# A change to a kernel

A Trainium2 kernel in raw Bass. Each change is traced through the code before it is run; then its result is given, and at the end why.

## The inputs

From the reference program:

~~~python
D_MODEL = 1024
BATCH = 1
SEQ = 512
DEPTH = 1
CHUNK = 64
EPS = 1e-6
GMLP_BLOCK = 128
GMLP_GROUPS = 4
GMLP_GROUP_DIM = 128
GMLP_WIDTH = GMLP_GROUPS * GMLP_GROUP_DIM
HG_HEADS = 8
HG_DK = 128
HG_DV = D_MODEL // HG_HEADS
HG_WIDTH = HG_HEADS * HG_DK
HG_VWIDTH = HG_HEADS * HG_DV
N_BRANCH = 2
D_FF = 4 * D_MODEL
IN_SPLITS = (GMLP_WIDTH, GMLP_WIDTH, HG_WIDTH, HG_WIDTH, HG_VWIDTH, HG_VWIDTH, D_MODEL, D_MODEL)
IN_COLS = sum(IN_SPLITS)
DEPTH_2 = 2
N_EVEN = (DEPTH_2 + 1) // 2
N_ODD = DEPTH_2 // 2
D_FF_2 = 2816
N_MOD = 9
ATT_HEADS = 4
ATT_QK_DIM = 64
ATT_V_DIM = 2 * ATT_QK_DIM
QK_COLS = ATT_HEADS * 2 * ATT_QK_DIM
ATT_WIDTH = ATT_HEADS * ATT_V_DIM
Q_BLOCK = 128
POOL_WINDOWS = (2, 4, 8, 16)
POOL_GROUPS = len(POOL_WINDOWS)
POOL_WIDTH = D_MODEL // 2
POOL_GROUP_DIM = POOL_WIDTH // POOL_GROUPS
AB_IN_WIDTH = 2 * QK_COLS + ATT_WIDTH + POOL_WIDTH
MIX_WIDTH = ATT_WIDTH + POOL_WIDTH
CONV_WIDTH = D_MODEL
CONV_K = 3
_drawn_inputs = setup_inputs
def setup_inputs(seed=0):
    out = dict(first_inputs(seed))
    for name, value in second_inputs(seed + 1).items():
        if name != "x":
            out[name + "_2"] = value
    return out
def setup_inputs(seed=0):
    import zlib
    import numpy as np
    out = dict(_drawn_inputs(seed))
    spreads = {}
    factors = {'gmlp_ln_g': 2.988,
     'gmlp_ln_b': 7.623,
     'hg_norm_g': 2.676,
     'qk_norm_g_2': 8.0,
     'lambda_q1_2': 64.0,
     'lambda_k1_2': 200.0,
     'lambda_q2_2': 4.299,
     'lambda_k2_2': 2.82,
     'subln_g_2': 2.913}
    for name, (base, spread) in spreads.items():
        noise = np.random.default_rng([zlib.crc32(name.encode()), seed]).standard_normal(out[name].shape)
        drawn = base * np.exp(spread * noise) if base else spread * noise
        out[name] = __import__('jax').numpy.asarray(drawn.astype(out[name].dtype))
    for name, factor in factors.items():
        out[name] = (out[name] * factor).astype(out[name].dtype)
    return out
~~~

## The kernel

This version passes the check below. Parts that the changes do not touch are left out, as marked.

~~~python
from contextlib import ExitStack
import concourse.bass as bass
from concourse import mybir
F32 = mybir.dt.float32
F32R = mybir.dt.float32r
I32 = mybir.dt.int32
U8 = mybir.dt.uint8
ALU = mybir.AluOpType
ACT = mybir.ActivationFunctionType
AX = mybir.AxisListType
ds = bass.ds
P = 128
EPS = 1e-6
class Steps:
    def __init__(self, sem, names, reps=1, base=0):
        self.sem, self.names, self.base, self.per = sem, list(names), base, len(names)
        assert len(set(self.names)) == self.per
        self.end = base + reps * self.per
        self.place = {n: k for k, n in enumerate(self.names)}
        self.cursor = 0
    def one(self, name):
        assert self.names[self.cursor % self.per] == name, (name, self.names[self.cursor % self.per])
        self.cursor += 1
        return 1
    def after(self, name, i=0):
        k = self.base + self.place[name] + 1
        return k + i * self.per if isinstance(i, int) else i * self.per + k
    def before(self, i=0):
        return self.base + i * self.per if isinstance(i, int) else i * self.per + self.base
# ... lines 30 to 37 left out
):
    _, S, D = x.shape
    DK = D // P
    NT = S // P
    PAN = 2 * P
    UNIT = DK * PAN
    GW = gmlp_ln_g.shape[1]
# ... lines 45 to 47 left out
    PAIRS = D // PAN
# ... lines 49 to 65 left out
    GROUPS = []
# ... lines 67 to 70 left out
    U_FFN = {}
    U_AB = U_ABO = U_C = U_CO = 0
    for l in range(2):
        for j in range(2):
# ... lines 75 to 79 left out
            for g, n in enumerate(GROUPS):
                U_FFN[l, j, g] = u
# ... lines 82 to 87 stand in the diff
        def sb(name, shape, dt, offset=None):
            size = {F32: 4, F32R: 4, I32: 4, U8: 1}[dt]
            for n in shape[1:]:
                size *= n
            if offset is None:
# ... lines 93 to 95 left out
        def sem(name):
            return ctx.enter_context(nc.semaphore(name))
        xT = sb("xT", [P, DK, S], F32)
        w_raw = sb("w_raw", [P, 2, UNIT], F32)
        w_hi = sb("w_hi", [P, 2, UNIT], F32R)
        w_lo = sb("w_lo", [P, 2, UNIT], F32R)
        a_hi = sb("a_hi", [P, DK, S], F32R)
        a_lo = sb("a_lo", [P, DK, S], F32R)
# ... lines 104 to 106 left out
        sq = sb("sq", [P, 2, S], F32)
        stats = sb("stats", [P, 2, S], F32)
        ssq, rstd = stats[:, 0, :], stats[:, 1, :]
        nt_place = cursor[0]
        nt = sb("nt", [P, 2, S], F32)
        ev = sb("ev", [P, 2, 2 * S], F32)
        hid = sb("hid", [P, 2 * S], F32)
# ... lines 114 to 129 left out
        small = sb("small", [P, 64], F32)
# ... lines 131 to 134 left out
        def ar(name, shape, dt, kb):
            return sb(name, shape, dt, arena + int(kb * KB))
# ... lines 137 to 140 left out
        b_hi = ar("b_hi", [P, DK, S], F32R, 48)
        b_lo = ar("b_lo", [P, DK, S], F32R, 64)
# ... lines 143 to 159 left out
        def level_scores(v):
            if v >= LAST:
                both = pm[:, :, 0:2 * DIAG].rearrange("p b (t n) -> p b t n", n=DIAG)
                return both[:, :, :, 0:P] if v == LV else both[:, :, :, P:DIAG]
            return pm[:, (v + 2) % 4, :].rearrange("p (t n) -> p t n", n=P // 2)
        DIAG = P + P // 2
# ... lines 166 to 177 left out
        gu = ar("gu", [P, GW // P, S], F32, 48)
# ... lines 179 to 198 left out
        out_ones_r = ar("out_ones_r", [P, P], F32R, 46)
        half_ones_r = ar("half_ones_r", [P, P], F32R, 47.5)
# ... lines 201 to 206 stand in the diff
        pm = ctx.enter_context(nc.psum_tensor("pm", [P, 4, S], F32))
        raw_landed = [sem("raw_landed0"), sem("raw_landed1")]
        hi_done = sem("weight_hi_act")
        lo_done = sem("weight_lo_dve")
        chunk_done = sem("chunk_done")
        out_taken = [sem("out_taken0"), sem("out_taken1")]
# ... lines 213 to 224 left out
        s_n_act, s_n_dve, s_n_pe = sem("norm_act"), sem("norm_dve"), sem("norm_pe")
# ... lines 226 to 233 left out
        s_mods = sem("mods")
        s_win = sem("windows_pool")
# ... lines 236 to 241 stand in the diff
                        + ["vec", "b0", "b1", "c1", "c2", "c3"])
        pre_pool = Steps(s_pre_pool, [f"add{j}{half}" for half in "ab" for j in (0, 2)])
        pre_act = Steps(s_pre_act, ["ec"])
        NORMS = ["mix", "ffn", "00", "01", "02", "10", "11", "12"]
        rows = [nt[:, 0, :], nt[:, 1, :], ev[:, 0, 0:S], ev[:, 0, S:2 * S], ev[:, 1, 0:S], ev[:, 1, S:2 * S],
                hid[:, 0:S], hid[:, S:2 * S]]
        TAIL = ["ffn", "00", "01", "02", "10", "11", "12"]
        H = [slice(0, S // 2), slice(S // 2, S)]
        tail_pe, tail_dve = Steps(s_tail_pe, TAIL), Steps(s_tail_dve, TAIL)
        norm_act, norm_dve, norm_pe = {}, {}, {}
# ... lines 252 to 291 left out
        hg_dve = Steps(s_h_dve, lv_names + ["kd0", "kd1", f"cp{LV}", f"cp{LAST}", "QQ0", "QQ1", "QQ2", "KD", "sql", "y1", "y2", "yl"],
                       reps=PAIRS, base=1)
# ... lines 294 to 302 left out
        ff_dve = Steps(s_f_dve, [f"{n}{v}" for v in range(4) for n in ("hid", "lo")], reps=FFG, base=1)
# ... lines 304 to 309 left out
        ffn_act, ffn_dve = {}, {}
        ba, bd = 0, 1
        for l in range(2):
            for j in range(2):
                for g, n in enumerate(GROUPS):
# ... lines 315 to 320 stand in the diff
        N_T = len(TILES)
        tile = [f"{h}{i}" for h, i in TILES]
        FILL = [(3, 2), (3, 2), (3, 3), (3, 2), (3, 2), (3, 3), (3, 2), (3, 2), (3, 3),
# ... lines 324 to 370 left out
        cv_act = Steps(s_c_act, ["hi"], reps=PAIRS)
# ... lines 372 to 376 left out
        def norm_cols(name):
            plain = {"mix": C_MIX, "ffn": C_FFN}
            if name in plain:
                return cols[:, plain[name]:plain[name] + DK], zero8[:, :]
            if name == "00":
                return pair_gain[:, :], mod[:, 0, 0:DK]
            l, j = int(name[0]), int(name[1])
            return mgain[:, 3 * l + j, :], mod[:, l, 3 * j * DK:(3 * j + 1) * DK]
# ... lines 385 to 389 left out
        def taken(eng, un, banks=2):
# ... lines 391 to 542 left out
        def _(pe):
            def product(slot, un, kc, hi, lo, wait_k=None, ks=None, between=None):
                pe.wait_ge(lo_done, at(un, 2, 1))
                pe.wait_ge(out_taken[slot], at(un, 1, 2 - slot))
                half_seen = False
                ks = ks or list(range(kc))
                order = [(k, b) for k in ks for b in range(2)]
                if wait_k is None:
                    order = [(k, b) for b in range(2) for k in ks]
                for k, b in order:
                    if between is not None and (k, b) == (ks[0], 1):
                        between()
                    if wait_k is not None and b == 0:
                        wait_k(k)
                    if k >= DK // 2 and not half_seen:
                        half_seen = True
                        pe.wait_ge(lo_done, at(un, 2, 2))
                    wh = w_hi[:, slot, k * PAN + b * P:k * PAN + (b + 1) * P]
                    wl = w_lo[:, slot, k * PAN + b * P:k * PAN + (b + 1) * P]
                    o = po[:, slot, b, :]
                    pe.matmul(o, wh, hi[:, k, :], start=(k == ks[0]), stop=False)
                    pe.matmul(o, wh, lo[:, k, :], start=False, stop=False)
                    mm = pe.matmul(o, wl, hi[:, k, :], start=False, stop=(k == ks[-1]))
                    if k == ks[-1]:
                        mm.then_inc(chunk_done, 1)
# ... lines 568 to 729 left out
                def ahead(j0, j1):
                    for j in range(j0, j1):
                        m = j // 16
                        sixteenth(m % 2, u0 + m, m in tokens, j % 16)
# ... lines 734 to 848 left out
            def last_down(u0, kc, wait_k):
# ... lines 850 to 863 left out
                for b, cols_ in ((0, slice(0, S)), (1, H[0]), (1, H[1])):
# ... lines 865 to 869 left out
                    for k in range(kc):
                        wh = w_hi[:, 1, k * PAN + b * P:k * PAN + (b + 1) * P]
                        wl = w_lo[:, 1, k * PAN + b * P:k * PAN + (b + 1) * P]
# ... lines 873 to 877 left out
                    else:
                        mm.then_inc(chunk_done, 1)
                    if b == 0:
                        turned(2)
# ... lines 882 to 887 stand in the diff
                for g, n in enumerate(GROUPS):
# ... lines 889 to 897 stand in the diff
                    if (l, j) == (1, 1) and g == len(GROUPS) - 1:
                        last_down(u0 + n, n, wait_k)
                        break
                    down(u0 + n, n, wait_k, then if g == len(GROUPS) - 1 else None)
# ... lines 902 to 904 left out
            def head_sum(v):
                if v == 3:
                    pe.wait_ge(s_a_act, at_act.after(f"sq{v}"))
# ... lines 908 to 1144 left out
        def _(act):
            def done(un):
                act.wait_ge(chunk_done, at(un, 2, 2))
            def weight_hi(un, halves=(0, 1), s=0):
                for h in halves:
                    part = slice(h * UNIT // 2, (h + 1) * UNIT // 2)
                    if h == 0:
                        act.wait_ge(raw_landed[s], at(un - s, 8, 16))
                        if not (isinstance(un, int) and un < 2):
                            act.wait_ge(chunk_done, at(un, 2, -2))
                    act.activation(w_hi[:, s, part], w_raw[:, s, part], ACT.Copy).then_inc(hi_done, 1)
# ... lines 1156 to 1485 left out
            def hidden_group(g, last=False):
                for k in range(DK):
                    if k < 4:
# ... lines 1489 to 1493 left out
                        act.wait_ge(s_f_dve, ff_dve.after(f"hid{k}", g))
                        act.activation(b_hi[:, 2 * k:2 * k + 2, :].rearrange("p b n -> p (b n)"), hid[:, :],
                                       ACT.Copy).then_inc(s_f_act, ff_act.one(f"hi{k}"))
                        weight_hi(un + 2, (1,), s=k % 2)
                    elif not last:
                        weight_hi(g * 8 + (U_FF + 2 + k), s=k % 2)
# ... lines 1500 to 1508 stand in the diff
                        act.activation(ev[:, 0, :], po[:, 0, :, :].rearrange("p b n -> p (b n)"), ACT.Silu)\
                            .then_inc(out_taken[0], 2)
                        weight_hi(un + 2, s=0)
                        weight_hi(un + 3, (0,), s=1)
                        act.wait_ge(out_taken[1], un + 4)
                        act.activation(b_hi[:, ds(i * 2, 2), :].rearrange("p b n -> p (b n)"), hid[:, :], ACT.Copy)\
                            .then_inc(s_w_act, ffn_act[l, j, g].one("hi"))
# ... lines 1516 to 1525 left out
            act.activation(ident_r[:, :], ident[:, :], ACT.Copy).then_inc(s_a_act, at_act.one("ir"))
            act.activation(causal_r[:, :], causal[:, :], ACT.Copy).then_inc(s_a_act, at_act.one("cr"))
# ... lines 1528 to 1693 left out
        def _(dve):
            def done(un):
                dve.wait_ge(chunk_done, at(un, 2, 2))
            def weight_lo(un, halves=(0, 1), s=0):
                for h in halves:
                    part = slice(h * UNIT // 2, (h + 1) * UNIT // 2)
                    dve.wait_ge(hi_done, at(un, 2, h + 1))
                    dve.tensor_tensor(w_lo[:, s, part], w_raw[:, s, part], w_hi[:, s, part].bitcast(F32),
                                      ALU.subtract).then_inc(lo_done, 1)
# ... lines 1703 to 1720 left out
            def add_plain(k):
                dve.wait_ge(s_n_act, norm_act["00"].after(f"sq{k}" if k < DK - 1 else "sq7b"))
                if k:
                    dve.wait_ge(s_fin_dve, fin_dve.after(f"p{k - 1}"))
                    ins = dve.tensor_tensor(plain_ssq, plain_ssq, sq[:, k % 2, :], ALU.add)
                else:
                    ins = dve.tensor_copy(plain_ssq, sq[:, 0, :])
                ins.then_inc(s_fin_dve, fin_dve.one(f"p{k}"))
            def add_sixth(name):
                na, nd = norm_act[name], norm_dve[name]
                dve.wait_ge(nd.sem, nd.after(f"add{DK - 3}"))
                for c, step in zip(H, (f"add{DK - 2}", "add6b")):
                    dve.wait_ge(s_n_act, na.after(f"sq{DK - 2}"))
                    if name == "00":
                        ins = dve.scalar_tensor_tensor(ssq[:, c], sq[:, 0, c], square_gain[:, DK - 2:DK - 1], ssq[:, c],
                                                       ALU.mult, ALU.add)
                    else:
                        ins = dve.tensor_tensor(ssq[:, c], ssq[:, c], sq[:, 0, c], ALU.add)
# ... lines 1739 to 1741 left out
            def norm_halves(name, u0, rest):
                na, nd = norm_act[name], norm_dve[name]
                gain, shift = norm_cols(name)
# ... lines 1745 to 1759 left out
                for k in range(DK):
                    if name == "00" and k == 3:
                        add_plain(DK - 1)
                    dve.wait_ge(s_n_act, na.after(f"hi{k}b"))
# ... lines 1764 to 1770 stand in the diff
                    s = (u0 + v) % 2
                    dve.wait_ge(out_taken[s], u0 + v - s + 2)
                    def gated(b, cols_=slice(0, S), s=s, v=v):
                        c = 2 * v + b
                        got = pm[:, 2, cols_] if cols_ is H[1] else po[:, s, b, cols_]
                        if gates is None:
                            return dve.tensor_tensor(xT[:, c, cols_], got, xT[:, c, cols_], ALU.add)
                        return dve.scalar_tensor_tensor(xT[:, c, cols_], got, gates[:, c:c + 1], xT[:, c, cols_],
                                                        ALU.mult, ALU.add)
                    dve.wait_ge(chunk_done, 2 * (u0 + v) + 1)
                    gated(0).then_inc(out_taken[s], 1)
                    if v == 3 and then in TAIL:
                        dve.wait_ge(s_tail_pe, tail_pe.after(then))
                        gated(1, H[0]).then_inc(s_tail_dve, tail_dve.one(then))
                        add_sixth(then)
                        def rest():
                            dve.wait_ge(chunk_done, 2 * (u0 + 3) + 2)
                            gated(1, H[1]).then_inc(out_taken[s], 1)
                        norm_halves(then, u0, rest)
# ... lines 1790 to 1796 stand in the diff
            for s in (s_h_dve, s_m_dve, s_f_dve, s_w_dve):
                dve.sem_inc(s, 1)
            for s in range(2):
                dve.sem_inc(out_taken[s], 2)
            dve.memset(small[:, :], 0.0).then_inc(s_pre_dve, pre_dve.one("zero"))
# ... lines 1802 to 2196 left out
            def last_residual(u0):
# ... lines 2198 to 2208 left out
                for v in range(3):
                    dve.wait_ge(out_taken[v % 2], u0 + v - v % 2 + 2)
                    for b in range(2):
                        dve.wait_ge(chunk_done, 2 * (u0 + v) + 1 + b)
# ... lines 2213 to 2217 left out
                dve.wait_ge(chunk_done, 2 * (u0 + 3) + 1)
# ... lines 2219 to 2221 left out
                added(3, 1, H[0]).then_inc(s_o_dve, out_dve.one("x7a"))
                dve.wait_ge(chunk_done, 2 * (u0 + 3) + 2)
                added(3, 1, H[1]).then_inc(s_o_dve, out_dve.one("x7b"))
# ... lines 2225 to 2230 stand in the diff
                    m0 = U_FFN[l, j, g] - U_FFN[l, j, 0]
                    def pair(i, ada):
                        un = i * 2 + U_FFN[l, j, g]
                        weight_lo(un + 2, s=0)
# ... lines 2235 to 2241 left out
                        dve.wait_ge(s_w_dve, fd.before(i))
# ... lines 2243 to 2245 left out
                        dve.wait_ge(s_w_act, fa.after("hi", i))
                        dve.tensor_tensor(b_lo[:, ds(i * 2, 2), :].rearrange("p b n -> p (b n)"), hid[:, :],
                                          b_hi[:, ds(i * 2, 2), :].rearrange("p b n -> p (b n)").bitcast(F32),
                                          ALU.subtract).then_inc(s_w_dve, fd.one("lo"))
                        weight_lo(un + 3, (1,), s=1)
                        if ada:
                            second_ada(m0 + 2 * i + 1)
# ... lines 2253 to 2258 stand in the diff
                    last = g == len(GROUPS) - 1
                    if (l, j, g) == (0, 0, 0):
                        dve.wait_ge(s_fin_dve, fin_dve.end)
                    if last and (l, j) == (1, 1):
                        last_residual(U_FFN[l, j, g] + n)
                        break
# ... lines 2265 to 2271 stand in the diff
            sum_ada(2 * FFG - 1)
            for k in range(15):
                ins = dve.memset(small[:, 16 + k:17 + k], 1.0 / (k + 1))
            ins.then_inc(s_a_dve, at_dve.one("inv"))
# ... lines 2276 to 2483 left out
~~~

## The check

Each version is built for the chip and then run in the instruction-level simulator with its race detector on. The run must end, and the outputs must be finite and agree with the reference within bounds. A version can fail by a data race, a semaphore race, a deadlock, NaN or inf, wrong values, a read of memory that it has not written, or a refusal by the build. The simulator fills memory that was never written with NaN and refuses most reads of bytes that still belong to an earlier tile.

## Change 1, to the kernel above

~~~diff
--- before.py
+++ after.py
@@ -82,6 +82,18 @@
                 u += n + 4
     U_END = u
     assert U_END % 2 == 0
+    SEVEN = [(0, 1), (1, 0), (1, 1)]
+    PLAIN_PAIRS = 2
+    def seven_from(l, j, g):
+        if (l, j) not in SEVEN:
+            return GROUPS[g] // 2
+        return PLAIN_PAIRS if g == 0 else 0
+    SEVEN_FIRST = {}
+    n_seven = 0
+    for l, j in SEVEN:
+        for g, n in enumerate(GROUPS):
+            SEVEN_FIRST[l, j, g] = n_seven - seven_from(l, j, g)
+            n_seven += n // 2 - seven_from(l, j, g)
     ctx = ExitStack()
     with ctx:
         cursor = [(nc.sbuf_usable_end - nc.sbuf_bytes_remaining + 31) // 32 * 32]
@@ -201,6 +213,40 @@
         def head_squares(buf, v):
             c = (0, 2, 1)[v]
             return buf[:, c:c + 2, :].rearrange("p c n -> p (c n)")
+        QT = S // 2
+        t_hi = ar("t_hi", [P, 3, 4, QT], F32R, 0)
+        t_lo = ar("t_lo", [P, 3, 4, QT], F32R, 12)
+        t_raw = ar("t_raw", [P, 3, 4, QT], F32, 12)
+        x_hi = ar("x_hi", [P, 3, UNIT // 2], F32R, 24)
+        x_lo = ar("x_lo", [P, 3, UNIT // 2], F32R, 36)
+        row_pairs = [nt[:, :, :]] + [b.rearrange("p (two n) -> p two n", two=2) for b in (ev[:, 0, :], ev[:, 1, :], hid[:, :])]
+        t1_raw = sq[:, :, :].rearrange("p a (two n) -> p (a two) n", two=2)
+        def in_ring(batch, main, extra):
+            if batch <= 4:
+                return main[:, (batch - 1) // 2, (batch - 1) % 2 * (UNIT // 2):(batch - 1) % 2 * (UNIT // 2) + UNIT // 2]
+            return extra[:, batch - 5, :]
+        def ring_hi(batch):
+            return in_ring(batch, w_hi, x_hi)
+        def ring_lo(batch):
+            return in_ring(batch, w_lo, x_lo)
+        def raw_block(s, n, k):
+            return w_raw[:, s, :].rearrange("p (k n) -> p k n", n=PAN)[:, 4 * k:4 * k + 4, n * P:(n + 1) * P]
+        def batch_raw(batch):
+            if batch <= 2:
+                return w_raw[:, batch - 1, :].rearrange("p (k n) -> p k n", n=PAN)[:, :, 0:P]
+            if batch == 3:
+                return stats[:, :, :].rearrange("p a n -> p (a n)")
+            return w_raw[:, (batch - 4) % 2, (batch - 4) // 2 * (UNIT // 2):((batch - 4) // 2 + 1) * (UNIT // 2)]
+        def batch_out(buf, batch):
+            return buf.rearrange("p (k n) -> p k n", n=P) if batch <= 2 else buf
+        def sum_block(s):
+            return stats[:, s, :].rearrange("p (k n) -> p k n", n=P)
+        def first_bank(s):
+            return po[:, s, 0, 0:QT]
+        def third_bank(s):
+            return pm[:, 2 * s, 0:QT]
+        def other_bank(s):
+            return po[:, s, 1, 0:QT]
         cv = ar("cv", [P, 2, S + 2], F32, 0)
         cy = ar("cy", [P, 2, S], F32, 6)
         po = ctx.enter_context(nc.psum_tensor("po", [P, 2, 2, S], F32))
@@ -236,6 +282,9 @@
         s_w_act, s_w_dve = sem("ffn_act"), sem("ffn_dve")
         s_a_act, s_a_dve, s_a_pe = sem("at_act"), sem("at_dve"), sem("at_pe")
         s_c_act, s_c_dve = sem("cv_act"), sem("cv_dve")
+        s_x_act, s_x_dve = sem("blocks_hi_act"), sem("blocks_lo_dve")
+        s_y_act, s_y_dve, s_y_pe = sem("seven_act"), sem("seven_dve"), sem("seven_pe")
+        s_t_act, s_t_dve = sem("token_sums_act"), sem("token_sums_dve")
         s_o_pe, s_o_dve, s_o_act = sem("out_pe"), sem("out_dve"), sem("out_act")
         pre_pe = Steps(s_pre_pe, [f"x{j}{half}" for half in "ab" for j in range(QUADS)] + ["vec", "b0", "b1"])
         pre_dve = Steps(s_pre_dve, ["zero"] + [f"x{j}{half}" for half in "ab" for j in range(QUADS)]
@@ -315,6 +364,14 @@
                     ffn_act[l, j, g] = Steps(s_w_act, ["hi"], reps=n // 2, base=ba)
                     ffn_dve[l, j, g] = Steps(s_w_dve, ["lo"], reps=n // 2, base=bd)
                     ba, bd = ffn_act[l, j, g].end, ffn_dve[l, j, g].end
+        x_act = Steps(s_x_act, [f"hi{b}" for b in range(1, 6)], reps=n_seven)
+        x_dve = Steps(s_x_dve, ["lo1", "s3g", "s2g", "s4g", "s1g", "lo2", "s3u", "s2u", "s4u", "s1u", "lo3", "lo4", "lo5"],
+                      reps=n_seven)
+        y_act = Steps(s_y_act, ["u1g", "u1u", "u2g", "u2u", "u3g", "u3u", "silu21", "silu22", "silu1"], reps=n_seven)
+        y_dve = Steps(s_y_dve, ["c11g", "c11u", "c22g", "c22u", "c12g", "mul21", "mul22", "c12u", "mul1"], reps=n_seven)
+        y_pe = Steps(s_y_pe, ["p1g", "p2g", "p1u", "p2u", "p6g", "p6u", "p7g", "p7u", "p4g", "p4u"], reps=n_seven)
+        t_dve = Steps(s_t_dve, ["step", "r1", "r3", "r2", "r4", "lo2", "lo3", "lo4", "lo1"], reps=len(SEVEN))
+        t_act = Steps(s_t_act, ["hi2", "hi3", "hi4", "hi1"], reps=len(SEVEN))
         TILES = [(h, i) for h in range(3) for i in range(NT)] + [(3, i) for i in reversed(range(NT))]
         def score_bank(n):
             return 2 if n > PAIRED and n % 2 else 0
@@ -882,6 +939,77 @@
                 for h, half in enumerate("ab"):
                     pe.wait_ge(s_o_dve, out_dve.after(f"x7{half}"))
                     chunk_turned(DK - 1, (2 * h, 2 * h + 1)).then_inc(s_o_pe, out_pe.one(f"t3{half}"))
+            def block_product(o, batch, place, hi, lo, start=False):
+                wh, wl = ring_hi(batch), ring_lo(batch)
+                for k in range(4):
+                    if batch <= 3:
+                        c = slice(place * 4 * P + k * P, place * 4 * P + (k + 1) * P)
+                    else:
+                        c = slice(k * PAN + place * P, k * PAN + (place + 1) * P)
+                    pe.matmul(o, wh[:, c], hi[:, k, :], start=(start and k == 0), stop=False, skip_group_check=True)
+                    pe.matmul(o, wh[:, c], lo[:, k, :], start=False, stop=False, skip_group_check=True)
+                    mm = pe.matmul(o, wl[:, c], hi[:, k, :], start=False, stop=(k == 3), skip_group_check=True)
+                return mm
+            b11 = (a_hi[:, 0:4, H[0]], a_lo[:, 0:4, H[0]])
+            b21 = (a_hi[:, 4:8, H[0]], a_lo[:, 4:8, H[0]])
+            b22 = (a_hi[:, 4:8, H[1]], a_lo[:, 4:8, H[1]])
+            t1 = (a_hi[:, 0:4, H[1]], a_lo[:, 0:4, H[1]])
+            t2, t3, t4 = [(t_hi[:, m], t_lo[:, m]) for m in range(3)]
+            def seven_products(l, j, g, i):
+                ug = U_FFN[l, j, g] + 2 * i
+                w = SEVEN_FIRST[l, j, g] + i
+                e = SEVEN.index((l, j))
+                head = i == seven_from(l, j, g)
+                opening = head and g == 0
+                pe.wait_ge(s_x_dve, x_dve.after("lo1", w))
+                if head:
+                    pe.wait_ge(out_taken[0], ug + 2)
+                else:
+                    pe.wait_ge(s_y_act, y_act.after("silu21", w - 1))
+                block_product(first_bank(0), 1, 0, *b11, start=True).then_inc(s_y_pe, y_pe.one("p1g"))
+                block_product(third_bank(0), 1, 1, *b21, start=True).then_inc(s_y_pe, y_pe.one("p2g"))
+                pe.wait_ge(s_x_dve, x_dve.after("lo2", w))
+                if head:
+                    pe.wait_ge(out_taken[1], ug + 2)
+                else:
+                    pe.wait_ge(s_y_dve, y_dve.after("mul21", w - 1))
+                block_product(first_bank(1), 2, 0, *b11, start=True).then_inc(s_y_pe, y_pe.one("p1u"))
+                block_product(third_bank(1), 2, 1, *b21, start=True).then_inc(s_y_pe, y_pe.one("p2u"))
+                pe.wait_ge(s_x_dve, x_dve.after("lo3", w))
+                pe.wait_ge(s_y_dve, y_dve.after("c11g", w))
+                if opening:
+                    pe.wait_ge(s_t_dve, t_dve.after("lo2", e))
+                block_product(first_bank(0), 3, 0, *t2).then_inc(s_y_pe, y_pe.one("p6g"))
+                pe.wait_ge(s_x_dve, x_dve.after("lo4", w))
+                if not head:
+                    pe.wait_ge(s_y_dve, y_dve.after("c12g", w - 1))
+                if opening:
+                    pe.wait_ge(s_t_dve, t_dve.after("lo1", e))
+                block_product(other_bank(0), 4, 1, *t1, start=True)
+                pe.wait_ge(s_y_dve, y_dve.after("c11u", w))
+                block_product(first_bank(1), 3, 1, *t2).then_inc(s_y_pe, y_pe.one("p6u"))
+                pe.wait_ge(s_y_act, y_act.after("u2g", w))
+                if opening:
+                    pe.wait_ge(s_t_dve, t_dve.after("lo3", e))
+                block_product(first_bank(0), 4, 0, *t3).then_inc(s_y_pe, y_pe.one("p7g"))
+                pe.wait_ge(s_x_dve, x_dve.after("lo5", w))
+                if not head:
+                    pe.wait_ge(s_y_dve, y_dve.after("c12u", w - 1))
+                block_product(other_bank(1), 5, 1, *t1, start=True)
+                pe.wait_ge(s_y_act, y_act.after("u2u", w))
+                block_product(first_bank(1), 5, 0, *t3).then_inc(s_y_pe, y_pe.one("p7u"))
+                pe.wait_ge(lo_done, 2 * ug + 2)
+                pe.wait_ge(s_y_act, y_act.after("u3g", w))
+                if opening:
+                    pe.wait_ge(s_t_dve, t_dve.after("lo4", e))
+                block_product(first_bank(0), 6, 1, *t4).then_inc(s_y_pe, y_pe.one("p4g"))
+                pe.wait_ge(s_y_dve, y_dve.after("c22g", w))
+                block_product(other_bank(0), 6, 0, *b22).then_inc(chunk_done, 2)
+                pe.wait_ge(lo_done, 2 * ug + 4)
+                pe.wait_ge(s_y_act, y_act.after("u3u", w))
+                block_product(first_bank(1), 7, 1, *t4).then_inc(s_y_pe, y_pe.one("p4u"))
+                pe.wait_ge(s_y_dve, y_dve.after("c22u", w))
+                block_product(other_bank(1), 7, 0, *b22).then_inc(chunk_done, 2)
             def ffn(l, j):
                 name = f"{l}{2 * j}"
                 then = {(0, 0): "01", (0, 1): "10", (1, 0): "11"}.get((l, j))
@@ -889,9 +1017,16 @@
                     u0 = U_FFN[l, j, g]
                     if g == 0:
                         first_products(u0, name)
-                    with pe.Fori(0 if g else 1, n // 2) as i:
-                        product(0, i * 2 + u0, DK, a_hi, a_lo)
-                        product(1, i * 2 + u0 + 1, DK, a_hi, a_lo)
+                    if (l, j) in SEVEN:
+                        for i in range(1, seven_from(l, j, g)):
+                            product(0, i * 2 + u0, DK, a_hi, a_lo)
+                            product(1, i * 2 + u0 + 1, DK, a_hi, a_lo)
+                        for i in range(seven_from(l, j, g), n // 2):
+                            seven_products(l, j, g, i)
+                    else:
+                        with pe.Fori(0 if g else 1, n // 2) as i:
+                            product(0, i * 2 + u0, DK, a_hi, a_lo)
+                            product(1, i * 2 + u0 + 1, DK, a_hi, a_lo)
                     if name == "00" and g == 2:
                         modulation(FFG + 2)
                     wait_k = lambda k: pe.wait_ge(s_w_dve, ffn_dve[l, j, g].after("lo", k // 2))
@@ -1500,9 +1635,130 @@
             with act.Fori(0, FFG - 1) as g:
                 hidden_group(g)
             hidden_group(FFG - 1, last=True)
+            def block_hi(batch, l, j, g, i):
+                ug = U_FFN[l, j, g] + 2 * i
+                w = SEVEN_FIRST[l, j, g] + i
+                head = i == seven_from(l, j, g)
+                if batch <= 2:
+                    act.wait_ge(raw_landed[batch - 1], 8 * ug + 16)
+                else:
+                    act.wait_ge(s_x_dve, x_dve.after({3: "s2u", 4: "s1g", 5: "s1u", 6: "s4g", 7: "s4u"}[batch], w))
+                if head and batch <= 4:
+                    act.wait_ge(chunk_done, 2 * ug - 2 + 2 * (batch > 2))
+                elif not head and batch <= 5:
+                    act.wait_ge(s_y_pe, y_pe.after({1: "p2g", 2: "p2u", 3: "p6u", 4: "p7g", 5: "p7u"}[batch], w - 1))
+                elif not head:
+                    act.wait_ge(chunk_done, 2 * ug - 2 + 2 * (batch - 7))
+                ins = act.activation(batch_out(ring_hi(batch), batch), batch_raw(batch), ACT.Copy)
+                if batch <= 5:
+                    ins.then_inc(s_x_act, x_act.one(f"hi{batch}"))
+                else:
+                    ins.then_inc(hi_done, 2)
+            def sums_hi(l, j):
+                e = SEVEN.index((l, j))
+                shift = norm_cols(f"{l}{2 * j}")[1]
+                act.wait_ge(s_t_dve, t_dve.after("r4", e))
+                for k in range(4):
+                    ins = act.activation(t_hi[:, 0, k, :], t_raw[:, 0, k, :], ACT.Identity, bias=shift[:, 4 + k:5 + k])
+                ins.then_inc(s_t_act, t_act.one("hi2"))
+                for k in range(4):
+                    ins = act.activation(t_hi[:, 1, k, :], t_raw[:, 1, k, :], ACT.Identity, bias=small[:, 40 + k:41 + k])
+                ins.then_inc(s_t_act, t_act.one("hi3"))
+                act.activation(t_hi[:, 2], t_raw[:, 2], ACT.Copy).then_inc(s_t_act, t_act.one("hi4"))
+            def first_sum_hi(l, j):
+                act.wait_ge(chunk_done, 2 * (U_FFN[l, j, 0] + 2 * PLAIN_PAIRS))
+                act.activation(a_hi[:, 0:4, H[1]], t1_raw, ACT.Copy).then_inc(s_t_act, t_act.one("hi1"))
+            def hidden_hi(l, j, g, i):
+                act.activation(b_hi[:, 2 * i:2 * i + 2, :].rearrange("p b n -> p (b n)"), hid[:, :], ACT.Copy)\
+                    .then_inc(s_w_act, ffn_act[l, j, g].one("hi"))
+            def seven_taken(l, j, g, i):
+                un = U_FFN[l, j, g] + 2 * i
+                w = SEVEN_FIRST[l, j, g] + i
+                head = i == seven_from(l, j, g)
+                more = i + 1 < GROUPS[g] // 2
+                def ahead(batch):
+                    if more:
+                        block_hi(batch, l, j, g, i + 1)
+                def kept(step, s, q, after):
+                    act.wait_ge(s_y_pe, y_pe.after(after, w))
+                    act.activation(ev[:, 1, q * QT:(q + 1) * QT], first_bank(s), ACT.Copy)\
+                        .then_inc(s_y_act, y_act.one(step))
+                if not head:
+                    act.wait_ge(s_y_dve, y_dve.after("c12g", w - 1))
+                kept("u1g", 0, 0, "p1g")
+                if not head:
+                    act.wait_ge(s_y_dve, y_dve.after("mul1", w - 1))
+                    hidden_hi(l, j, g, i - 1)
+                    act.wait_ge(s_y_dve, y_dve.after("c12u", w - 1))
+                kept("u1u", 1, 2, "p1u")
+                ahead(1)
+                kept("u2g", 0, 0, "p6g")
+                ahead(2)
+                kept("u2u", 1, 2, "p6u")
+                kept("u3g", 0, 1, "p7g")
+                if not more:
+                    next_hi(un + 2, 0)
+                ahead(3)
+                kept("u3u", 1, 3, "p7u")
+                ahead(4)
+                act.wait_ge(s_y_pe, y_pe.after("p4g", w))
+                act.activation(ev[:, 0, 2 * QT:3 * QT], first_bank(0), ACT.Silu).then_inc(s_y_act, y_act.one("silu21"))
+                ahead(5)
+                ahead(6)
+                if not more:
+                    next_hi(un + 3, 1)
+                act.wait_ge(s_y_dve, y_dve.after("c22g", w))
+                act.activation(ev[:, 0, 3 * QT:4 * QT], ev[:, 0, 3 * QT:4 * QT], ACT.Silu)\
+                    .then_inc(s_y_act, y_act.one("silu22"))
+                ahead(7)
+                act.wait_ge(s_y_dve, y_dve.after("c12g", w))
+                act.activation(ev[:, 0, 0:2 * QT], ev[:, 0, 0:2 * QT], ACT.Silu).then_inc(s_y_act, y_act.one("silu1"))
+                if not more:
+                    act.wait_ge(s_y_dve, y_dve.after("mul1", w))
+                    hidden_hi(l, j, g, i)
+            def next_hi(un, s):
+                act.wait_ge(raw_landed[s], 8 * (un - s) + 16)
+                for h in range(2):
+                    part = slice(h * UNIT // 2, (h + 1) * UNIT // 2)
+                    act.activation(w_hi[:, s, part], w_raw[:, s, part], ACT.Copy).then_inc(hi_done, 1)
+            def seven_group(l, j, g, n):
+                for i in range(seven_from(l, j, g)):
+                    un = U_FFN[l, j, g] + 2 * i
+                    done(un)
+                    if i == 0:
+                        act.wait_ge(s_t_dve, t_dve.after("r4", SEVEN.index((l, j))))
+                    act.activation(ev[:, 0, :], po[:, 0, :, :].rearrange("p b n -> p (b n)"), ACT.Silu)\
+                        .then_inc(out_taken[0], 2)
+                    if i + 1 < PLAIN_PAIRS:
+                        weight_hi(un + 2, s=0)
+                        weight_hi(un + 3, (0,), s=1)
+                        act.wait_ge(out_taken[1], un + 4)
+                        hidden_hi(l, j, g, i)
+                        weight_hi(un + 3, (1,), s=1)
+                        if i == 0:
+                            sums_hi(l, j)
+                        continue
+                    block_hi(1, l, j, g, i + 1)
+                    block_hi(2, l, j, g, i + 1)
+                    act.wait_ge(out_taken[1], un + 4)
+                    hidden_hi(l, j, g, i)
+                    block_hi(3, l, j, g, i + 1)
+                    first_sum_hi(l, j)
+                    for batch in range(4, 8):
+                        block_hi(batch, l, j, g, i + 1)
+                for i in range(seven_from(l, j, g), n // 2):
+                    seven_taken(l, j, g, i)
+                if g + 1 < len(GROUPS):
+                    for v in range(2):
+                        weight_hi(U_FFN[l, j, g] + n + v + 2, s=v % 2)
+                    for batch in range(1, 8):
+                        block_hi(batch, l, j, g + 1, 0)
             def ffn(l, j, before):
                 norm_halves(f"{l}{2 * j}", before)
                 for g, n in enumerate(GROUPS):
+                    if (l, j) in SEVEN:
+                        seven_group(l, j, g, n)
+                        continue
                     with act.Fori(0, n // 2) as i:
                         un = i * 2 + U_FFN[l, j, g]
                         done(un)
@@ -1764,7 +2020,7 @@
                     dve.scalar_tensor_tensor(a_lo[:, k, :], rows[k], shift[:, k:k + 1], a_hi[:, k, :].bitcast(F32),
                                              ALU.add, ALU.subtract).then_inc(nd.sem, nd.one(f"lo{k}"))
                 weight_lo(u0 + 5, s=1)
-            def residual(u0, gates=None, then=None, more=True, beside=None):
+            def residual(u0, gates=None, then=None, more=True, beside=None, ahead=None):
                 for v in range(4):
                     if then is not None and v:
                         add_squares(then, (2 * v - 2, 2 * v - 1))
@@ -1790,7 +2046,9 @@
                         break
                     dve.wait_ge(chunk_done, 2 * (u0 + v) + 2)
                     gated(1).then_inc(out_taken[s], 1)
-                    if v < 2 or (more and (v == 2 or then is None)):
+                    if ahead is not None and v >= 2:
+                        ahead(v)
+                    elif v < 2 or (more and (v == 2 or then is None)):
                         weight_lo(u0 + v + 2, s=s)
                     if beside is not None:
                         beside(v)
@@ -2225,6 +2483,203 @@
                 dve.wait_ge(s_o_pe, out_pe.after("t3b"))
                 dve.wait_ge(stored[1], 16)
                 dve.tensor_copy(ev[:, 1, S:2 * S], pm[:, 3, :]).then_inc(s_o_dve, out_dve.one("e3b"))
+            def block_lo(batch, l, j, g, i):
+                ug = U_FFN[l, j, g] + 2 * i
+                w = SEVEN_FIRST[l, j, g] + i
+                if batch <= 5:
+                    dve.wait_ge(s_x_act, x_act.after(f"hi{batch}", w))
+                else:
+                    dve.wait_ge(hi_done, 2 * ug + 2 + 2 * (batch - 6))
+                ins = dve.tensor_tensor(batch_out(ring_lo(batch), batch), batch_raw(batch),
+                                        batch_out(ring_hi(batch), batch).bitcast(F32), ALU.subtract)
+                if batch <= 5:
+                    ins.then_inc(s_x_dve, x_dve.one(f"lo{batch}"))
+                else:
+                    ins.then_inc(lo_done, 2)
+            def block_sum(step, l, j, g, i):
+                w = SEVEN_FIRST[l, j, g] + i
+                c = step[-1]
+                s = "gu".index(c)
+                if step[:2] == "s3":
+                    dve.wait_ge(s_x_dve, x_dve.after("lo1" if c == "g" else "lo2", w))
+                    out_, a, b, op = raw_block(s, 0, 0), raw_block(s, 0, 0), raw_block(s, 1, 0), ALU.subtract
+                elif step[:2] == "s2":
+                    dve.wait_ge(s_x_dve, x_dve.after("s3" + c, w))
+                    out_, a, b, op = sum_block(s), raw_block(s, 1, 1), raw_block(s, 0, 0), ALU.subtract
+                elif step[:2] == "s4":
+                    dve.wait_ge(s_x_dve, x_dve.after("s2" + c, w))
+                    out_, a, b, op = raw_block(s, 0, 1), raw_block(s, 0, 1), sum_block(s), ALU.subtract
+                else:
+                    dve.wait_ge(s_x_dve, x_dve.after("s3" + c, w))
+                    out_, a, b, op = raw_block(s, 1, 0), raw_block(s, 1, 0), raw_block(s, 1, 1), ALU.add
+                dve.tensor_tensor(out_, a, b, op).then_inc(s_x_dve, x_dve.one(step))
+            def raw_sums(l, j):
+                e = SEVEN.index((l, j))
+                shift = norm_cols(f"{l}{2 * j}")[1]
+                dve.tensor_tensor(small[:, 40:44], shift[:, 4:8], shift[:, 0:4], ALU.subtract)\
+                    .then_inc(s_t_dve, t_dve.one("step"))
+                dve.wait_ge(s_n_dve, norm_dve[f"{l}{2 * j}"].after(f"t{DK - 1}b"))
+                def both(step, out_, a, b, op):
+                    for m in range(2):
+                        ins = dve.tensor_tensor(out_(m), a(m), b(m), op)
+                    ins.then_inc(s_t_dve, t_dve.one(step))
+                def summed(buf):
+                    return lambda m: buf[:, 2 * m:2 * m + 2, :]
+                def rows_of(first, half):
+                    return lambda m: row_pairs[first + m][:, :, H[half]]
+                both("r1", summed(t1_raw), rows_of(0, 1), rows_of(0, 0), ALU.subtract)
+                both("r3", summed(t_raw[:, 1]), rows_of(2, 1), rows_of(0, 1), ALU.subtract)
+                dve.wait_ge(s_t_dve, t_dve.after("r3", e))
+                both("r2", summed(t_raw[:, 0]), summed(t_raw[:, 1]), rows_of(0, 0), ALU.add)
+                dve.wait_ge(s_t_dve, t_dve.after("r2", e))
+                both("r4", summed(t_raw[:, 2]), rows_of(2, 0), summed(t_raw[:, 0]), ALU.subtract)
+            def sums_lo(l, j):
+                e = SEVEN.index((l, j))
+                shift = norm_cols(f"{l}{2 * j}")[1]
+                dve.wait_ge(s_t_act, t_act.after("hi2", e))
+                for k in range(4):
+                    ins = dve.scalar_tensor_tensor(t_lo[:, 0, k, :], t_raw[:, 0, k, :], shift[:, 4 + k:5 + k],
+                                                   t_hi[:, 0, k, :].bitcast(F32), ALU.add, ALU.subtract)
+                ins.then_inc(s_t_dve, t_dve.one("lo2"))
+                dve.wait_ge(s_t_act, t_act.after("hi3", e))
+                for k in range(4):
+                    ins = dve.scalar_tensor_tensor(t_lo[:, 1, k, :], t_raw[:, 1, k, :], small[:, 40 + k:41 + k],
+                                                   t_hi[:, 1, k, :].bitcast(F32), ALU.add, ALU.subtract)
+                ins.then_inc(s_t_dve, t_dve.one("lo3"))
+                dve.wait_ge(s_t_act, t_act.after("hi4", e))
+                dve.tensor_tensor(t_lo[:, 2], t_raw[:, 2], t_hi[:, 2].bitcast(F32), ALU.subtract)\
+                    .then_inc(s_t_dve, t_dve.one("lo4"))
+            def first_sum_lo(l, j):
+                dve.wait_ge(s_t_act, t_act.after("hi1", SEVEN.index((l, j))))
+                dve.tensor_tensor(a_lo[:, 0:4, H[1]], t1_raw, a_hi[:, 0:4, H[1]].bitcast(F32), ALU.subtract)\
+                    .then_inc(s_t_dve, t_dve.one("lo1"))
+            def hidden_lo(l, j, g, i):
+                dve.wait_ge(s_w_act, ffn_act[l, j, g].after("hi", i))
+                dve.tensor_tensor(b_lo[:, 2 * i:2 * i + 2, :].rearrange("p b n -> p (b n)"), hid[:, :],
+                                  b_hi[:, 2 * i:2 * i + 2, :].rearrange("p b n -> p (b n)").bitcast(F32),
+                                  ALU.subtract).then_inc(s_w_dve, ffn_dve[l, j, g].one("lo"))
+            def seven_taken(l, j, g, i):
+                un = U_FFN[l, j, g] + 2 * i
+                w = SEVEN_FIRST[l, j, g] + i
+                head = i == seven_from(l, j, g)
+                more = i + 1 < GROUPS[g] // 2
+                count = 2 * (i + 1 - seven_from(l, j, g))
+                def lo(batch):
+                    if more:
+                        block_lo(batch, l, j, g, i + 1)
+                def total(step):
+                    if more:
+                        block_sum(step, l, j, g, i + 1)
+                def first_block(c, out_):
+                    s = "gu".index(c)
+                    dve.wait_ge(s_y_act, y_act.after("u1" + c, w))
+                    dve.wait_ge(s_y_pe, y_pe.after("p2" + c, w))
+                    dve.tensor_tensor(out_, ev[:, 1, 2 * s * QT:(2 * s + 1) * QT], third_bank(s), ALU.add)\
+                        .then_inc(s_y_dve, y_dve.one("c11" + c))
+                def fourth_block(c, out_):
+                    s = "gu".index(c)
+                    dve.wait_ge(s_y_act, y_act.after("u3" + c, w))
+                    dve.tensor_tensor(out_, ev[:, 1, (2 * s + 1) * QT:(2 * s + 2) * QT], other_bank(s), ALU.add)\
+                        .then_inc(s_y_dve, y_dve.one("c22" + c))
+                def second_block(c, out_):
+                    s = "gu".index(c)
+                    done(un + s)
+                    dve.tensor_tensor(out_, ev[:, 1, 2 * s * QT:(2 * s + 1) * QT], other_bank(s), ALU.add)\
+                        .then_inc(s_y_dve, y_dve.one("c12" + c))
+                if not head:
+                    dve.wait_ge(s_y_dve, y_dve.after("mul1", w - 1))
+                first_block("g", ev[:, 0, 0:QT])
+                if not head:
+                    hidden_lo(l, j, g, i - 1)
+                dve.wait_ge(s_w_dve, ffn_dve[l, j, g].before(i))
+                first_block("u", hid[:, 0:QT])
+                lo(1)
+                total("s3g")
+                total("s2g")
+                total("s4g")
+                total("s1g")
+                lo(2)
+                total("s3u")
+                total("s2u")
+                fourth_block("g", ev[:, 0, 3 * QT:4 * QT])
+                total("s4u")
+                total("s1u")
+                if not more:
+                    weight_lo(un + 2, s=0)
+                lo(3)
+                fourth_block("u", hid[:, 3 * QT:4 * QT])
+                lo(4)
+                lo(5)
+                lo(6)
+                second_block("g", ev[:, 0, QT:2 * QT])
+                dve.wait_ge(s_y_pe, y_pe.after("p4u", w))
+                dve.wait_ge(s_y_act, y_act.after("silu21", w))
+                dve.tensor_tensor(hid[:, 2 * QT:3 * QT], ev[:, 0, 2 * QT:3 * QT], first_bank(1), ALU.mult)\
+                    .then_inc(s_y_dve, y_dve.one("mul21"))
+                dve.wait_ge(s_y_act, y_act.after("silu22", w))
+                dve.wait_ge(s_y_dve, y_dve.after("c22u", w))
+                dve.tensor_tensor(hid[:, 3 * QT:4 * QT], hid[:, 3 * QT:4 * QT], ev[:, 0, 3 * QT:4 * QT], ALU.mult)\
+                    .then_inc(s_y_dve, y_dve.one("mul22"))
+                if not more:
+                    dve.wait_ge(s_y_dve, y_dve.after("c12g", w))
+                    dve.sem_inc(out_taken[0], count)
+                    weight_lo(un + 3, s=1)
+                second_block("u", hid[:, QT:2 * QT])
+                if not more:
+                    dve.wait_ge(s_y_dve, y_dve.after("c12u", w))
+                    dve.sem_inc(out_taken[1], count)
+                lo(7)
+                dve.wait_ge(s_y_act, y_act.after("silu1", w))
+                dve.wait_ge(s_y_dve, y_dve.after("c12u", w))
+                dve.tensor_tensor(hid[:, 0:2 * QT], hid[:, 0:2 * QT], ev[:, 0, 0:2 * QT], ALU.mult)\
+                    .then_inc(s_y_dve, y_dve.one("mul1"))
+                if not more:
+                    hidden_lo(l, j, g, i)
+            def blocks_ahead(v, l, j, g):
+                if v == 2:
+                    block_lo(1, l, j, g, 0)
+                    for step in ("s3g", "s2g", "s4g", "s1g"):
+                        block_sum(step, l, j, g, 0)
+                    block_lo(2, l, j, g, 0)
+                    for step in ("s3u", "s2u", "s4u", "s1u"):
+                        block_sum(step, l, j, g, 0)
+                else:
+                    for batch in range(3, 8):
+                        block_lo(batch, l, j, g, 0)
+            def seven_group(l, j, g, n):
+                if g == 0:
+                    raw_sums(l, j)
+                for i in range(seven_from(l, j, g)):
+                    un = U_FFN[l, j, g] + 2 * i
+                    last = i + 1 == PLAIN_PAIRS
+                    if last:
+                        block_lo(1, l, j, g, i + 1)
+                        for step in ("s3g", "s2g", "s4g", "s1g"):
+                            block_sum(step, l, j, g, i + 1)
+                        block_lo(2, l, j, g, i + 1)
+                        for step in ("s3u", "s2u", "s4u", "s1u"):
+                            block_sum(step, l, j, g, i + 1)
+                    else:
+                        weight_lo(un + 2, s=0)
+                    done(un + 1)
+                    dve.wait_ge(out_taken[0], un + 4)
+                    dve.wait_ge(s_w_dve, ffn_dve[l, j, g].before(i))
+                    dve.tensor_tensor(hid[:, :], ev[:, 0, :], po[:, 1, :, :].rearrange("p b n -> p (b n)"),
+                                      ALU.mult).then_inc(out_taken[1], 2)
+                    if last:
+                        hidden_lo(l, j, g, i)
+                        block_lo(3, l, j, g, i + 1)
+                        first_sum_lo(l, j)
+                        for batch in range(4, 8):
+                            block_lo(batch, l, j, g, i + 1)
+                        continue
+                    weight_lo(un + 3, (0,), s=1)
+                    hidden_lo(l, j, g, i)
+                    weight_lo(un + 3, (1,), s=1)
+                    if i == 0:
+                        sums_lo(l, j)
+                for i in range(seven_from(l, j, g), n // 2):
+                    seven_taken(l, j, g, i)
             def ffn(l, j, before):
                 for g, n in enumerate(GROUPS):
                     fd, fa = ffn_dve[l, j, g], ffn_act[l, j, g]
@@ -2253,6 +2708,8 @@
                     if (l, j) == (0, 0):
                         for i in range(n // 2):
                             pair(i, True)
+                    elif (l, j) in SEVEN:
+                        seven_group(l, j, g, n)
                     else:
                         with dve.Fori(0, n // 2) as i:
                             pair(i, False)
@@ -2265,7 +2722,9 @@
                     residual(U_FFN[l, j, g] + n, gate[:, 3 * l + 2 * j, :],
                              {(0, 0): "01", (0, 1): "10", (1, 0): "11"}[l, j] if last else None,
                              beside=(lambda v: second_ada(m0 + n + v) if m0 + n + v < FFG * DK else None)
-                             if (l, j) == (0, 0) else None)
+                             if (l, j) == (0, 0) else None,
+                             ahead=(lambda v: blocks_ahead(v, l, j, g + 1))
+                             if (l, j) in SEVEN and not last else None)
                 return U_FFN[l, j, len(GROUPS) - 1] + GROUPS[-1]
             ffn(0, 0, U_FF + 8 * FFG - 4)
             turn_ada(2 * FFG - 1)
~~~

### Trace

1. Hunks in order.
 - `SEVEN`, `PLAIN_PAIRS`, `SEVEN_FIRST`: which FFNs and pairs change, and a running pair index `w`.
 - Views: `t_hi` 0–12 KB, `t_lo`/`t_raw` 12–24, `x_hi` 24–36, `x_lo` 36–48 of the arena; rings over `w_hi`/`w_lo`; sums in `stats`, `sq` and in place in `w_raw`; banks `po[:, s, 0]`, `po[:, s, 1]`, `pm[:, 0]`, `pm[:, 2]`.
 - Seven semaphores, `Steps` for x, y, t.
 - PE: `seven_products`, and the pair loop unrolled for `SEVEN`.
 - ACT: `block_hi`, `sums_hi`, `seven_taken`, `seven_group`.
 - DVE: `residual(ahead=)`, `block_lo`, `block_sum`, `raw_sums`, `seven_taken`, `blocks_ahead`.

2. Is the algebra right? With A_nk = `raw_block(s, n-1, k-1)`: s3 = A11−A21 in place; s2 = A22−s3; s4 = A12−s2; s1 = A21+A22. Tokens: t1 = B12−B11, t3 = B22−B12, t2 = t3+B11, and `r4` gives B21−t2, the negative of the usual T4. The first bank sums p1+p6+p7+A22·(B21−t2) = C21. The other bank holds s1·t1, so u3 plus it is C22; adding s4·B22 and u2 gives C12. C11 = p1+p2. All four agree.

3. Rows lack the shift. t1 cancels it; t2 needs `shift[4:8]`, t3 needs shift[4:8]−shift[0:4] (`small[:, 40:44]`), t4 none. `sums_hi` and `sums_lo` add exactly these.

4. Does each batch name the right weights? UNIT = 2048, half = 1024. Batches 1 and 2 pack column block 0 over eight k: place 0 is A11, place 1 is A12. Batch 3 is `stats`: S2 gate, then S2 up. Batches 4/5 are the first half of `w_raw[s]`: block 0 is S3 (with t3), block 1 is S1 (with t1). Batches 6/7 are the second half: block 0 S4 (b22), block 1 A22 (t4). `block_product` slices `k * PAN + place * P` for these, which fits.

5. Do the in-place sums destroy something unread? s3 waits for `lo1` or `lo2`, which waits for the matching hi, so the A11/A12 readers are finished. s2 and s1 wait for s3, s4 for s2. Batch 4 waits `s1g`, 5 `s1u`, 6 `s4g`, 7 `s4u`, 3 `s2u`. `lo_done` rises by 2 for a unit only at batch 6 or 7, the last reader of its raw slot. The load queue's wait lines are left out; the totals it could wait for are unchanged.

6. Ring reuse. Non-head: batches 1..5 wait p2g, p2u, p6u, p7g, p7u of w−1, each the last reader of its slot; place 1 of batches 4 and 5 is issued earlier on PE, and matmuls complete in program order by the Trainium skill's TensorE page. Batch 6 waits chunk_done 2·ug−2, reached by the previous pair's S4 gate product; batch 7 waits 2·ug. Head: 2·ug−2 frees slot 0 and 2·ug slot 1; batches 5..7 follow on ACT behind the 2·ug wait.

7. PSUM groups. Could a second `start` wipe a partial sum? By the PSUM page a start clears bits over one 2 KiB bank; `po[:, s, 0]`, `po[:, s, 1]`, `pm[:, 0]`, `pm[:, 2]` are separate banks, each with one start per pair. Later parts use start=False, so they add.

8. Bank collisions. First bank 0: u1g read, then p6g waits c11g, which waits u1g; p7g waits u2g; p4g waits u3g; next p1g waits silu21. Bank 1: the same with c11u, u2u, u3u and mul21. Other bank: c22 waits u3, after p7 and therefore after the S1·t1 block; the S4 product waits c22; the next start waits c12. `pm[:, 0]`: p2g of w+1 comes after p6g of w, which waited c11g. No overlap.

9. Scratch. `ev[:, 1]` quarter 0: u2g waits p6g, hence c11g; next u1g waits c12g of w−1. Quarter 2: next u1u waits c12u. `ev[:, 0]` quarter 2: silu21 follows p4g, behind p1u, which waited mul21 of w−1. `hid`: c11u waits `before(i)`, the previous lo, which follows the previous hi.

10. First pairs. ACT overwrites `ev[:, 0]` rows only after `r4`; DVE overwrites `hid` after its own reads. `first_sum_hi` replaces a_hi[0:4, H1] after chunk_done 2·(U+4), exactly the four plain units U..U+3. All later pairs of that FFN use the seven products, which never read B12. `t_lo` aliases `t_raw`: lo2 waits hi2, and hi2 waits r4, so r4's read of `t_raw[:, 0]` is over.

11. Deadlock, middle pair. ACT: u1g, hidden_hi(i−1), u1u, hi1, u2g, hi2, u2u, u3g, hi3, u3u, hi4, silu21, hi5, hi6, silu22, hi7, silu1. DVE: c11g, hidden_lo, c11u, lo1, sums, lo2, s3u, s2u, c22g, s4u, s1u, lo3, c22u, lo4–lo6, c12g, mul21, mul22, c12u, lo7, mul1. hi2 needs unit un+3 landed, permitted by lo7 of the preceding turn. hi3 needs s2u, ahead of c22g on DVE. hi6 needs the S4 gate product, needing c22g; hi7 needs c22u. Each is issued before DVE blocks on the dependent lo. No cycle. The orders match the `Steps` names, so `one` does not assert.

12. Head pairs: at group 0, i=1, ACT issues hi1 and hi2 before waiting out_taken[1]; DVE needs only those before its multiply. At a later group, `blocks_ahead` v=2 uses batches 1 and 2 (unit u0+2 done), v=3 the rest after u0+3. Closed.

13. Last pair: `next_hi(un+2, 0)` follows p7g, so ring batches 1 and 2 are read; `next_hi(un+3, 1)` follows p4g. `sem_inc(out_taken[0], count)` follows c12g and silu21; with PLAIN_PAIRS 2 at g=0, 4 + 2(n/2−2) = n, what the down product's wait expects. out_taken[1] follows c12u, whose count includes mul21.

14. `continue` on ACT skips the rest of the old loop body, partly left out. For g+1 < len, `weight_hi` of units +2, +3 and the next blocks replace it, matching DVE's `weight_lo` for v<2 and `blocks_ahead`. What the last group did there is not printed.

15. Aliases: `x_lo` 36–48 covers `out_ones_r` (46) and `half_ones_r` (47.5), `t_hi` covers `cv` and `cy`; their write places are left out. `raw_sums` waits `t7b` of the norm, which needs the whole residual, so earlier phases' arena readers are finished. Each DVE op has at most one PSUM input.

16. Weighing: no printed line fails. Riskiest new access is t1 written over a_hi/a_lo's upper token half, closed by `act.wait_ge(chunk_done, 2 * (U_FFN[l, j, 0] + 2 * PLAIN_PAIRS))`. Remaining risk lies in the unseen arena users. The forecast is a pass.

Verdict before the run: it passes the check (chance of passing: 75 in 100).

### Result

The version failed with a data race.

~~~text
RaceCondition: Single-core race (core 0)
WRITE(x_hi_132) without proper synchronization with prior op READ(x_hi_132) which is PE instruction #7104, but this WRITE is only synchronized with PE instructions through #7102.
Prior Instruction I-7113 :  PE Matmult out=[dt.float32@po_set+512:[[2048, 128], [1, 256]]] in=[dt.float32r@a_lo_54_set+2304:[[4096, 128], [1, 256]], dt.float32r@x_hi_132_set+1024:[[3072, 128], [1, 128]]] start_tensor_calc=False stop_tensor_calc=False tile_size=(128, 128) tile_position=(0, 0) 
Current Instruction I-16400 : ACT Activation out=[dt.float32r@x_hi_132_set+1024:[[3072, 128], [1, 1024]]] in=[dt.float32@w_raw_50_set+1024:[[4096, 128], [1, 1024]], 0, 1, 0] func=ActivationFunctionType.Copy  update:S[weight_hi_act]+=2
~~~

## Trying a fix

ACT I-16400 copies `w_raw` from element 1024 into `x_hi` from 1024: batch 6 of the next pair. PE #7104 (I-7113) reads that block with `a_lo` at 4·512+256, output `po`+512: this is `block_product(other_bank(0), 6, 0, *b22)`. ACT is covered only through #7102, likely the `p4g` increment awaited before `silu21`. With `ug` the new pair's first unit, the old pair's gate and up products bring `chunk_done` to 2·ug−2 and 2·ug. The added line `2 * ug - 2 + 2 * (batch - 7)` instead waits 2·ug−4 for batch 6 and 2·ug−2 for batch 7, so step 6 misread it. A repair can supply 2·ug−2 and 2·ug; changing 7 to 6 there mends both batches, and the lo writes follow their hi copies.

~~~diff
--- before.py
+++ after.py
@@ -1649,5 +1649,5 @@
                     act.wait_ge(s_y_pe, y_pe.after({1: "p2g", 2: "p2u", 3: "p6u", 4: "p7g", 5: "p7u"}[batch], w - 1))
                 elif not head:
-                    act.wait_ge(chunk_done, 2 * ug - 2 + 2 * (batch - 7))
+                    act.wait_ge(chunk_done, 2 * ug - 2 + 2 * (batch - 6))
                 ins = act.activation(batch_out(ring_hi(batch), batch), batch_raw(batch), ACT.Copy)
                 if batch <= 5:
~~~

Each copy now waits for the last product that reads its ring block. The stronger waits could deadlock, but the old gate product needs `c22g` and the up product `c22u`. DVE reaches these before `lo(6)` and `lo(7)`, and their own inputs come from hi copies that ACT issues earlier. No count changes. Batches 1 to 5 wait for the correct readers. The remaining risk is a second fault, hidden so far, in left-out arena users or at later group heads. Chance of passing: 77 in 100.

The patched version passed the check.

The run confirms that the changed index ends the reported race without a deadlock; the patched version was not run on a chip. Batches 6 and 7 were changed together, so batch 7's part is not proven separately. The patch cures the fault. It gives up the overlap of each copy with the product still reading its block, and keeps the whole seven-product scheme. The printed code shows no other place that needs mending.

## Why change 1 failed

A ring block may be overwritten only after its last reader has completed. The rule comes from the code and the message; the Trainium skill's architecture page calls unsynchronised access to the same memory a real hazard, so a chip could multiply with overwritten weights (not run). Before the change, `weight_hi` guarded each slot with `act.wait_ge(chunk_done, at(un, 2, -2))`, the count after the slot's previous unit.

The trace in hindsight. Step 6 failed: "Batch 6 waits chunk_done 2·ug−2, reached by the previous pair's S4 gate product; batch 7 waits 2·ug." It stated the values that would be needed, without putting batch = 6 and 7 into the printed expression.

Step 11 repeated the error: "hi6 needs the S4 gate product" and "hi7 needs c22u" are false of the failing version and hold in the patched version. Its finding of no cycle survives there. Step 16's "no printed line fails" is therefore false too: the wait line for batches 6 and 7 is printed. The step named the write over a_hi/a_lo as the riskiest access instead of the ring reuse.

To carry over. When a ring slot is reused under a wait computed from an index, substitute every index value and compare each number with the count that the slot's last reader produces, in the same pair's numbering.
